# A change to a kernel

A Trainium2 kernel in Tile. Each change is traced through the code before it is run; then its result is given, and at the end why.

## The inputs

From the reference program:

~~~python
D_MODEL = 1024
BATCH = 1
SEQ = 128
DEPTH = 2
DEC_BATCH = 1
DEC_SEQ = 1024
PAST_LEN = 128
GRID_W = 64
HEAD_DIM = 64
BRANCH_WIDTH = D_MODEL // 2
A_HEADS = BRANCH_WIDTH // HEAD_DIM
A_KV_HEADS = A_HEADS // 4
A_GROUP = A_HEADS // A_KV_HEADS
B_GROUPS = 4
B_GROUP_WIDTH = BRANCH_WIDTH // B_GROUPS
POOL_WINDOWS = (2, 4, 8, 16)
C_HEADS = BRANCH_WIDTH // HEAD_DIM
C_WIDTH = C_HEADS * HEAD_DIM
NA_ROWS = 8
NA_COLS = 16
D_HEADS = 8
D_NOPE = 64
D_ROPE = 32
D_V = 64
D_WIDTH = D_HEADS * D_V
D_Q_LORA = 384
D_KV_LORA = 256
Q_BLOCK = 128
ROPE_THETA = 10000.0
EPS = 1e-6
N_EVEN = (DEPTH + 1) // 2
N_ODD = DEPTH // 2
EVEN_IN_SIZES = (A_HEADS * HEAD_DIM, A_KV_HEADS * HEAD_DIM, A_KV_HEADS * HEAD_DIM, BRANCH_WIDTH, BRANCH_WIDTH, BRANCH_WIDTH)
ODD_IN_SIZES = (C_WIDTH, C_WIDTH, C_WIDTH, C_WIDTH, D_Q_LORA, D_KV_LORA, D_ROPE, D_WIDTH)
EVEN_IN = sum(EVEN_IN_SIZES)
ODD_IN = sum(ODD_IN_SIZES)
kernel_name = 'hybrid_flow_prefix_trunk_step'
~~~

The reference program's inputs, by name, type and shape:

~~~text
x_prompt: float32 [1, 128, 1024]
x_sample: float32 [1, 1024, 1024]
cache_a_k: float32 [1, 1, 128, 2, 64]
cache_a_v: float32 [1, 1, 128, 2, 64]
cache_c_k: float32 [1, 1, 128, 8, 64]
cache_c_v: float32 [1, 1, 128, 8, 64]
cache_d_ckv: float32 [1, 1, 128, 256]
cache_d_kpe: float32 [1, 1, 128, 32]
c: float32 [1, 1024]
c_ctx: float32 [1024]
w_mod: float32 [2, 1024, 3072]
b_mod: float32 [2, 3072]
g_pre: float32 [2, 1024]
g_post: float32 [2, 1024]
w_in_e: float32 [1, 1024, 2304]
a_q_norm: float32 [1, 64]
a_k_norm: float32 [1, 64]
b_map: float32 [1, 4, 128, 128]
b_scale: float32 [1, 512]
w_out_e: float32 [1, 1024, 1024]
w_in_o: float32 [1, 1024, 3232]
c_rpb: float32 [1, 8, 15, 31]
d_q_norm: float32 [1, 384]
d_w_uq: float32 [1, 384, 768]
d_kv_norm: float32 [1, 256]
d_w_ukv: float32 [1, 256, 1024]
w_out_o: float32 [1, 1024, 1024]
~~~

## The kernel

This version passes the check below. Parts that the changes do not touch are left out, as marked.

~~~python
from contextlib import ExitStack
import concourse.bass as bass
import concourse.tile as tile
from concourse import mybir
F32 = mybir.dt.float32
F32R = mybir.dt.float32r
AF = mybir.ActivationFunctionType
ALU = mybir.AluOpType
AX = mybir.AxisListType
PSUM = bass.MemoryType.PSUM
DRAM = bass.MemoryType.DRAM
D = 1024
# ... lines 13 to 17 left out
def f32(ap):
    return ap.bitcast(F32)
def weave(main, fill, frac=1.0):
# ... lines 21 to 42 left out
class Kern:
    def __init__(self, nc, tc, I, O, es):
        self.nc, self.tc, self.I, self.O, self.es = nc, tc, I, O, es
# ... lines 46 to 48 left out
        self.ps = es.enter_context(tc.tile_pool(name="ps", bufs=1, space=PSUM))
        self.tmp = self.pnp = self.Gd = None
    def S(self, shape, dt=F32, name="s"):
        return self.slab.tile(shape, dt, tag="s", bufs=NS_SLAB, name=name)
    def W(self, shape, dt=F32, name="w"):
        return self.slab.tile(shape, dt, tag="w", bufs=NW_SLAB, name=name)
    def A(self, name="pa"):
        return self.ps.tile([128, 512], F32, tag="A", bufs=NA, name=name)
    def B(self, name="pb"):
        return self.ps.tile([128, 512], F32, tag="B", bufs=8 - NA, name=name)
    C = B
    def T(self, shape, dt=F32, tag="t", bufs=2):
        pool = self.pnp if self.pnp is not None and tag in ("hf", "xss", "xs2", "xd", "xr") else self.tmp
        return pool.tile(shape, dt, tag=tag, bufs=bufs, name=tag)
    def K(self, shape, dt=F32, name="k"):
        return self.cst.tile(shape, dt, tag=name, bufs=1, name=name)
# ... lines 65 to 70 left out
    def mm(self, out, l, r, st=True, sp=True):
        self.nc.tensor.matmul(out=out, lhsT=l, rhs=r, start=st, stop=sp)
# ... lines 73 to 76 left out
    def tr(self, out, in_):
        n = in_.shape[0]
        self.nc.tensor.transpose(out, in_, self.ident[0:n, 0:n])
    def dma(self, out, in_):
        self.nc.sync.dma_start(out=out, in_=in_)
    def acopy(self, out, in_, scale=None):
        if scale is None:
            self.nc.scalar.copy(out=out, in_=in_)
        else:
            self.nc.scalar.activation(out=out, in_=in_, func=AF.Copy, scale=scale)
    def vcopy(self, out, in_):
        self.nc.vector.tensor_copy(out=out, in_=in_)
    def vtt(self, out, a, b, op=ALU.mult):
        self.nc.vector.tensor_tensor(out=out, in0=a, in1=b, op=op)
    def ptt(self, out, a, b, op=ALU.mult):
        self.nc.gpsimd.tensor_tensor(out=out, in0=a, in1=b, op=op)
    def stt(self, out, a, s, b, op0=ALU.mult, op1=ALU.mult):
        self.nc.vector.scalar_tensor_tensor(out=out, in0=a, scalar=s, in1=b, op0=op0, op1=op1)
    def vts(self, out, a, s1, s2=None, op0=ALU.mult, op1=ALU.add):
        if s2 is None:
            self.nc.vector.tensor_scalar(out=out, in0=a, scalar1=s1, scalar2=None, op0=op0)
        else:
            self.nc.vector.tensor_scalar(out=out, in0=a, scalar1=s1, scalar2=s2, op0=op0, op1=op1)
# ... lines 100 to 106 left out
        nc, I = self.nc, self.I
# ... lines 108 to 114 left out
    def setup(self):
        nc, I = self.nc, self.I
        self.ident = self.K([128, 128], name="ident")
        self.dma(self.ident, I["k_ident"])
        self.gpre = self.K([128, 2, 8], name="gpre")
        self.dma(self.gpre, I["g_pre"].rearrange("l (k p) -> p l k", p=128))
        self.eps = self.K([128, 1], name="eps")
        nc.vector.memset(self.eps, EPS)
        self.ones = self.K([128, 32], name="ones")
        nc.vector.memset(self.ones, 1.0)
        self.sh = [self.K([128, 8, 2], name=f"sh{l}") for l in range(2)]
        self.sc = [self.K([128, 8, 2], name=f"sc{l}") for l in range(2)]
        self.ggrow = [self.K([128, 256], name=f"ggrow{l}") for l in range(2)]
        self.oneh = self.K([128, 2, 128], F32R, name="oneh")
    def setup2(self):
# ... lines 130 to 137 stand in the diff
        self.dma(dst, bass.AP(tensor=src.tensor, offset=src.offset, ap=[[n, 4], [0, 32], [1, n]]))
    def mod_block_load(self, kp):
        r = []
        for i in range(2):
            for h in range(2):
# ... lines 143 to 145 left out
                r.append(t)
        return r
    def mod_block(self, kp, wt):
        ps = self.C("modps")
# ... lines 150 to 156 left out
    def mod_block_end(self, kp, ps, mrow):
        self.tr(ps[:, 128:256], mrow)
        v = ps[:, 128:256].rearrange("p (j r) -> p j r", j=4)
        ks = slice(2 * kp, 2 * kp + 2)
# ... lines 161 to 163 left out
    def mod_ss(self, l):
        I = self.I
# ... lines 166 to 178 left out
        def fin():
            ps = box["ps"]
            bm = self.W([128, 512], name="bm")
            self.bcast_rows(bm, I["b_mod"][l], 512)
            mrow = self.W([128, 512], name="mrow")
            self.vtt(mrow, ps, bm, ALU.add)
            box["m"] = mrow
# ... lines 186 to 194 left out
        L = [(1, lambda: load(0))]
# ... lines 196 to 200 left out
    def mod_gate(self, l, al=None):
        I = self.I
        al = al or self.W
# ... lines 204 to 213 left out
        def fin():
            bm = al([128, 2, 256], name="bg")
            self.bcast_rows(bm[:, 0], I["b_mod"][l, 2048:3072], 256)
            self.bcast_rows(bm[:, 1], I["g_post"][l], 256)
            self.vtt(self.ggrow[l], box["ps"][:, 0:256], bm[:, 0], ALU.add)
            self.vtt(self.ggrow[l], self.ggrow[l], bm[:, 1])
        L = [(1, lambda: load(0))]
# ... lines 221 to 239 left out
    def prenorm_k(self, l, g, k, xn, hi, lo, veng=False):
# ... lines 241 to 243 left out
        hf = self.T([128, 384], tag="hf")
# ... lines 245 to 294 left out
        C = [slice(512 * n, 512 * n + 512) for n in range(2)]
# ... lines 296 to 308 left out
        def fin():
            s2 = box["s2"]
            ss = self.T([128, 1], tag="xss")
            self.vtt(ss, s2[:, 0:1], s2[:, 1:2], ALU.add)
            r = self.rstd(ss, D, [128, 1], "x")
            for n in range(2):
                self.stt(x[:, C[n]], box["y"][1][:, n], r, x[:, C[n]], ALU.mult, ALU.add)
                store(x[:, C[n]], C[n])
        L = []
# ... lines 318 to 328 left out
        def p1():
            s2 = box["s2"]
            ss = self.T([128, 1], tag="xss")
            self.vtt(ss, s2[:, 0:1], s2[:, 1:2], ALU.add)
            box["r"] = self.rstd(ss, D, [128, 1], "x")
        def p2():
            y, x = box["y"], box["x"]
            for n in range(2):
                self.stt(y[:, n], box["a"][n], box["r"], gg[:, n])
                c = slice(512 * n, 512 * n + 512)
                self.vtt(x[:, c], x[:, c], y[:, n], ALU.add)
            put(x, y.rearrange("p a b -> p (a b)"))
        return [(1, p0), (1, p1), (1, p2)]
class Chunk:
    def __init__(self, kn, src, n, kt=8, alloc="w", veng=False):
        self.veng = veng
        self.kn, self.src, self.n, self.kt = kn, src, n, kt
        self.al = kn.W if alloc == "w" else kn.S
# ... lines 347 to 349 left out
    def load1(self, i, al=None):
# ... lines 351 to 361 left out
    def load(self, al=None):
# ... lines 363 to 371 left out
class Stream:
    def __init__(self, chunks):
        self.c, self.nl, self.ns = chunks, 0, 0
    def need(self, i):
        while self.ns <= min(i, len(self.c) - 1):
            self._load(self.ns)
            self.c[self.ns].split()
            self.ns += 1
# ... lines 380 to 396 left out
    t1 = kn.T([128, nt, nh, 64], tag="t1")
# ... lines 398 to 410 left out
def layer0(kn):
    nc, I, O = kn.nc, kn.I, kn.O
# ... lines 413 to 415 left out
    p1 = kn.open_tmp("t0")
# ... lines 417 to 422 left out
        kn.xnorm(xn[t], kn.W([128, 1024], name="sqx"), xn[t])
# ... lines 424 to 428 left out
    kn.bm0 = kn.W([128, 4, 128], name="bm0")
# ... lines 430 to 490 left out
    wl = Stream([Chunk(kn, w_in[:, 0:256], 256, veng=True), Chunk(kn, w_in[:, 256:512], 256, veng=True)])
# ... lines 492 to 522 left out
    for c, w in rt.values():
        for i in range(2):
            kn.ptt(c[:, i], cs[:, i], w[:, i, None, :].to_broadcast([128, 8, 64]))
    wl.need(0)
    wl._load(1)
    kvg(6, range(9))
    kvg(7, range(9))
    p1.__exit__(None, None, None)
# ... lines 531 to 544 stand in the diff
        k = kn.T([128, 4, 2, 64], tag="k", bufs=3)
        kb[i] = k
        if i < 2:
# ... lines 548 to 556 left out
    def kv2(i):
        k = kb[i]
        c, w = rt["k"]
        if i < 2:
            rope_tok(kn, k, 4, 2, c[:, 0, 4 * i:4 * i + 4], c[:, 1, 4 * i:4 * i + 4], [k])
        else:
            kn.ptt(k[:, 0], k[:, 0], w[:, 0, None, :].to_broadcast([128, 2, 64]))
            kn.dma(O[2][0, 0], k[:, 0])
# ... lines 565 to 593 stand in the diff
        q = kn.T([128, 2, 4, 64], tag="q")[:, 0:nt]
        heads_rms(kn, ps.rearrange("p (t h d) -> p t h d", h=4, d=64), q, (nt, 4))
        outs = [Qs[2 * c + i][:, t:t + nt, :].rearrange("p t (h d) -> p t h d", h=2) for i in range(2)]
        if t < 8:
            rope_tok(kn, q, nt, 4, rt["q"][0][:, 0, t:t + nt], rt["q"][0][:, 1, t:t + nt], outs)
        else:
            for i in range(2):
                kn.ptt(outs[i][:, 0], q[:, 0, 2 * i:2 * i + 2], w[:, 0, None, :].to_broadcast([128, 2, 64]))
    def q_main(c):
        L = []
        for t0 in range(0, 9, 2):
            nt = min(2, 9 - t0)
            box = {}
            def g(t, k0, k1, t0=t0, nt=nt, box=box):
# ... lines 608 to 611 left out
                for k in range(k0, k1):
                    kn.mm3(box["b"][:, 256 * t:256 * t + 256], hTh[k][:, x], hTl[k][:, x], ch.hi(k), ch.lo(k), k == 0, k == 7)
                if k1 == 8 and t == nt - 1:
                    q_evac(c, t0, nt, box["b"])
            for t in range(nt):
                for k0, k1 in ((0, 3), (3, 6), (6, 8)):
                    L.append((330 * (k1 - k0), lambda t=t, k0=k0, k1=k1, g=g: g(t, k0, k1)))
        return L
    def q_alloc(c):
        for i in range(2):
            Qs[2 * c + i] = kn.S([128, 9, 128], name=f"Q{2 * c + i}")
    gl = []
    for g in range(4):
        gl += [("u", g, 1280 + 128 * g), ("gb", g, 1792 + 128 * g)]
# ... lines 626 to 635 stand in the diff
    q_alloc(1)
    fill = mods[2:]
    fill = fill[:4] + [(1, lambda: gs._load(0))] + fill[4:]
    fill.insert(-5, (1, lambda: gs.need(0)))
    weave(q_main(1), fill, 0.9)
    p1.__exit__(None, None, None)
    p2 = kn.open_tmp("t0b")
    kn.oTs = [dict(), dict()]
# ... lines 644 to 647 left out
    kn.vcopy(bmh, bmr)
    kn.vtt(bml, bmr, f32(bmh), ALU.subtract)
# ... lines 650 to 653 left out
    kn.dma(icn, bass.AP(tensor=src.tensor, offset=src.offset, ap=[[0, 128], [1, 64]]))
    kn.oTp = kn.W([128, 8, 128], name="oTp")
    def ch_main(i, evac):
        L = []
# ... lines 658 to 671 left out
    def pool_mixer(g, u, up, put):
        w = 2 << g
        box = {}
        def chain(src, n):
            cur, lo, hi = src, 0, n + 16
            for s in range(g + 1):
# ... lines 678 to 682 left out
                lo, hi, cur = a, b, nxt
# ... lines 684 to 716 left out
    units = [UnitA(kn, p, hf, Qs, KH, KL, V) for p in range(4) for hf in range(2)]
    for i, (kind, g, _) in enumerate(gl):
        fill = [(1, lambda i=i: gs.ahead(i))]
# ... lines 720 to 744 left out
            a, b = (0, 8) if i == 8 else (8, nm)
            fill += mods0[a:b]
        if i == 10:
# ... lines 748 to 754 stand in the diff
        f()
# ... lines 756 to 761 stand in the diff
        self.last = p == 3 and hf == 1
        self.early = False
    def mpiece(self, h, t, c):
        kn = self.kn
        if h == 0 and t == 0 and c == 0:
            self.mx = kn.K1([128, 2, 4, 3], name="mx0") if self.early else kn.T([128, 2, 4, 3], tag="mx")
        b = kn.B("mp")[:, 0:384]
        kn.mm(b, self.mlhs(h, t), self.mrhs(h, 384 * c, 384 * c + 384))
# ... lines 770 to 787 stand in the diff
        hts = [(h, t) for h in range(2) for t in range(4)]
        for h, t, c in [(h, t, c) for c in range(3) for h, t in hts] if early else [(h, t, c) for h, t in hts for c in range(3)]:
            L.append((self.mc, lambda h=h, t=t, c=c: self.mpiece(h, t, c)))
        return L + [(300, self.mprep)], [(220, lambda: self.mrows(0)), (220, lambda: self.mrows(1))]
    def scores(self, kt, h):
        kn = self.kn
        a = kn.A("st")
        ps = self.spasses(kt, h)
# ... lines 796 to 802 stand in the diff
            return
        if kt == 1:
            self.acc = kn.W([128, 2, 512], name="acc")
# ... lines 806 to 818 stand in the diff
        kn = self.kn
        R = ColSums(kn)
        def f0():
            g = self.gT()
            kn.vtt(g, g, self.pv)
        return [(1, f0), (440, lambda: R.sums(lambda h, c: self.acc[:, h, 256 * c:256 * c + 256])), (1, R.split),
                (1, lambda: None), (440, lambda: R.spread(self.gT()))]
class ColSums:
    def __init__(self, kn):
        self.kn = kn
    def sums(self, src):
        kn = self.kn
# ... lines 831 to 837 left out
    def half(self, i):
        c = slice(128 * i, 128 * i + 128)
        self.kn.nc.vector.reciprocal(out=self.R[:, c], in_=self.b[:, c])
    def split(self):
        kn = self.kn
# ... lines 843 to 845 left out
        kn.vtt(hl[:, 1], self.R, f32(hl[:, 0]), ALU.subtract)
    def spread(self, g):
        kn, hl = self.kn, self.hl
        b = kn.B("rb")
        for c in range(2):
# ... lines 851 to 856 stand in the diff
        fill, rows = units[i + 1].maxima() if i + 1 < len(units) else ([], [])
        other = (extra or {}).pop(i, [])
        if two and i + 2 < len(units):
            other = other + units[i + 2].prep()
        if not two and i + 1 < len(units):
            fill = ([] if i + 1 in skip else units[i + 1].prep() + [(4000, lambda: None)]) + merge(fill, other, 5)
        else:
            fill = merge(fill, other, 0) if fill else other
        main = []
        for kt in range(u.nkt):
            for h in range(2):
                main.append((220 * u.npass, lambda u=u, kt=kt, h=h: u.scores(kt, h)))
            if kt < 2 and tail:
                main.append(tail.pop(0))
            elif tail:
                main.append(tail.pop(0))
# ... lines 873 to 885 stand in the diff
        self.kv = p // 2
        self.Q, self.KH, self.KL, self.V = Qs[p], KH[self.kv], KL[self.kv], V
    def prep(self, alloc=None):
# ... lines 889 to 961 stand in the diff
    def s5():
        pv = kn.B("pvp")
        for p in range(4):
            for h in range(2):
                kv = p // 2
                kn.mm(pv[64 * h:64 * h + 64, 128 * p:128 * p + 128], Vp[:, 64 * kv:64 * kv + 64], X["P"][:, 2 * p + h])
        g = kn.oTp[:, 0:4, :]
        kn.vtt(g, g, v4(pv))
        Pv = X["P"].rearrange("p (c i h) q -> p c h i q", c=2, h=2)
        X["R"] = ColSums(kn)
# ... lines 972 to 979 stand in the diff
    def __init__(self, kn, l):
        self.kn, self.l, self.t = kn, l, {}
    def make(self, g, k, xn):
        if k not in self.t:
            self.t[k] = [self.kn.S([128, 1152], F32R, name=f"hT1{s}{k}") for s in "hl"]
        self.kn.prenorm_k(self.l, g, k, xn, self.hi(k, g), self.lo(k, g))
    def hi(self, k, g, a=0, b=384):
        return self.t[k][0][:, 384 * g + a:384 * g + b]
    def lo(self, k, g, a=0, b=384):
        return self.t[k][1][:, 384 * g + a:384 * g + b]
def outproj(kn, l, xsrc, put, store, ocs=None, last=None):
    box = [dict() for _ in range(9)]
# ... lines 992 to 1008 left out
    def run(wo, fills):
        for t in range(9):
# ... lines 1011 to 1023 left out
            if t == 8 and last:
                main, fin = kn.out_last(box[8], wo, (4, 5, 6, 7, 0, 1, 2, 3), gg[1], last)
                weave(main, pa + [(1, lambda: store(7, box[7]["x"]))], 0.9)
                return [(1, fin)]
# ... lines 1028 to 1030 left out
def attention_A(kn, units, Qs, KHp, KLp, Vp):
    I = kn.I
    kn.pn = kn.tc.tile_pool(name="pn", bufs=1)
    kn.pnp = kn.pn.__enter__()
    p3 = kn.open_tmp("t1")
    wo = Chunk(kn, I["w_out_e"][0], 1024, 8, "s")
    L = prompt_A(kn, Qs, KHp, KLp, Vp)
    side = {}
    for i, (u, kt) in enumerate(((0, 2), (1, 2), (2, 2), (5, 2), (6, 2), (6, 5), (7, 0), (7, 3))):
        side.setdefault((u, kt), []).append((1, lambda i=i: wo.load1(i)))
# ... lines 1041 to 1047 stand in the diff
    H = HT(kn, 1)
    xn = [None] * 9
    def put(t, x, y):
# ... lines 1051 to 1053 left out
    tail = run_units(kn, units, side, extra={0: kn.mod_gate(1, kn.S), 7: [(18000, lambda: None)] + pre})
    pg = lambda g, ks: [(350, lambda g=g, k=k: H.make(g, k, xn[3 * g:3 * g + 3])) for k in ks]
    mix = lambda ks: [a for k in ks for g in range(2) for a in pg(g, (k,))]
# ... lines 1057 to 1071 left out
    kn.cmask = kn.T([128, 64], tag="cmask", bufs=1)
    kn.dma(kn.cmask, I["k_cmask"])
    oc, tail, gd = layer1(kn, H, st, last + pg(2, range(8)))
# ... lines 1075 to 1077 left out
    L, tail, wo = layer1_latent(kn, H, gd, st, tail, pre, oc)
    tail = tail[:-1] + [(4000, lambda: None), tail[-1], (2000, lambda: None)] + L.prompt_norm()
    tail.insert(-1, (2000, lambda: None))
    for _, f in run(wo, {0: tail}):
# ... lines 1082 to 1086 left out
        self.kn, self.H, self.st, self.i = kn, H, st, i
    def atoms(self, evac, gs=(0, 1, 2)):
        kn, H = self.kn, self.H
        L = []
# ... lines 1091 to 1107 left out
        self.KL = [kn.S([128, 1152], F32R, name="cKL") for _ in range(2)]
        self.KLp = [kn.T([128, 128], F32R, tag=f"cKLp{h}", bufs=1) for h in range(2)]
# ... lines 1110 to 1119 left out
class NeighborPair:
    def __init__(self, kn, p, oc, sh):
        self.kn, self.p, self.oc, self.sh = kn, p, oc, sh
        self.KL, self.KLp = sh.KL, sh.KLp
# ... lines 1124 to 1126 left out
        kn, nc = self.kn, self.kn.nc
# ... lines 1128 to 1130 left out
        T = self.tab[h, part] = kn.W([128, 64 * n + 128], name="EZ"[part])
# ... lines 1132 to 1135 left out
        kn, nc = self.kn, self.kn.nc
        n = (14, 9)[part]
        T = self.tab[h, part]
# ... lines 1139 to 1144 left out
    def k_split(self, b, n, KH, KL, pool=False):
        kn = self.kn
        rs = [slice(64 * h, 64 * h + 64) for h in range(2)]
# ... lines 1148 to 1157 left out
        kn, p = self.kn, self.p
# ... lines 1159 to 1161 left out
        kn = self.kn
        self.KH = [kn.S([128, 1152], F32R, name="cKH") for _ in range(2)]
        self.KHp = [kn.T([128, 128], F32R, tag=f"cKHp{h}", bufs=1) for h in range(2)]
# ... lines 1165 to 1168 left out
        kn, p = self.kn, self.p
# ... lines 1170 to 1177 left out
        kn, p = self.kn, self.p
# ... lines 1179 to 1184 left out
        kn, p = self.kn, self.p
# ... lines 1186 to 1189 left out
        kn = self.kn
# ... lines 1191 to 1193 left out
        kn, p = self.kn, self.p
# ... lines 1195 to 1203 left out
        self.QP = [self.kn.S([128, 1152], F32R, name="cQP") for _ in range(2)]
    def q_evac(self, g, b):
        kn = self.kn
        c = slice(384 * g, 384 * g + 384)
        rs = [slice(64 * h, 64 * h + 64) for h in range(2)]
# ... lines 1209 to 1215 left out
        kn = self.kn
# ... lines 1217 to 1221 left out
        kn = self.kn
# ... lines 1223 to 1225 left out
        L = []
# ... lines 1227 to 1236 left out
        kn, nc = self.kn, self.kn.nc
        q = slice(128 * t, 128 * t + 128)
        QP, KH, KL = self.QP[h], self.KH[h], self.KL[h]
        mx = kn.T([128, 2], tag="cmx", bufs=4)
# ... lines 1241 to 1256 left out
        T = self.tab[h, 0 if edge else 1]
# ... lines 1258 to 1270 left out
        tiles = [(0, 128, 0)] + [(128 + 128 * i, 128, 1 + row0 // 2 + i) for i in range(4)]
# ... lines 1272 to 1275 left out
        kn = self.kn
# ... lines 1277 to 1290 left out
        kn = self.kn
# ... lines 1292 to 1295 left out
        for i, (_, _, vt) in enumerate(tiles):
# ... lines 1297 to 1299 left out
    def norm(self, hf):
        kn, nc, p = self.kn, self.kn.nc, self.p
        n = 4 if hf < 2 else 1
        g = self.G[:, 512 * hf:512 * hf + 512] if hf < 2 else kn.oTp[:, p, :]
        pv, sm = self.pv, self.sms[hf]
# ... lines 1305 to 1321 left out
    def attend(self, lag=2):
        kn = self.kn
        seq = [(t, h) for t in range(9) for h in range(2)]
        st, pts, L = {}, {}, []
# ... lines 1326 to 1333 left out
        def tr(n):
            pts[n] = self.st2(*st[n])
        def pv(n):
# ... lines 1337 to 1358 left out
def layer1(kn, H, st, fill0):
    oc = kn.dram.tile([9, 128, 8, 128], F32, name="oc")
    kn.oTp = kn.W([128, 8, 128], name="oTp1")
# ... lines 1362 to 1365 left out
    def pre(L, i, a=4, b=8):
# ... lines 1367 to 1374 left out
        L = proj(0).atoms(n.k_evac, (g,))
# ... lines 1376 to 1389 left out
    kn.Gd = [None] * 4
# ... lines 1391 to 1400 left out
    for p in range(4):
# ... lines 1402 to 1404 left out
        main, tail = n.attend()
# ... lines 1406 to 1416 left out
        fill = last_k + A + [(1, m.q_start)] + pre(proj(c + 1).atoms(m.q_evac), c + 1)
# ... lines 1418 to 1420 left out
        fill = merge(tab[0], tail) + [(1, m.silu)] + tab[1]
        V = pre(m.v_atoms(proj(c + 2)), c + 2)
        K = proj(c + 3).atoms(m.k_evac, (0, 1))
        K = [(1, m.k_start)] + K[:3] + [(1, lambda: st.need(c + 4))] + K[3:6] + [(1, lambda: st._load(c + 5))] + K[6:]
        weave(V + K, fill, 0.6)
        last_k = proj(c + 3).atoms(m.k_evac, (2,))
        for _ in range(2):
            last_k.pop(0)[1]()
class UnitD(Unit):
    npass = 3
    mc = 250
    def __init__(self, kn, p, hf, L):
        super().__init__(kn, p, hf, 4 + p, 96 ** -0.5)
        self.L = L
    def prep(self):
# ... lines 1436 to 1442 stand in the diff
    def fin(self):
        def put():
            t = slice(4 * self.hf, 4 * self.hf + 4)
            self.kn.dma(self.L.oc[t, :, 4 + self.p, :].rearrange("t p q -> p t q"), self.gT().rearrange("p (t q) -> p t q", q=128))
        return super().fin() + ([(1, put)] if self.p < 3 else [])
    def mlhs(self, h, t):
        return self.QH[0:96, h, 128 * t:128 * t + 128]
# ... lines 1450 to 1460 stand in the diff
    def __init__(self, kn, H):
        self.kn, self.H = kn, H
        self.kpe = kn.K1([128, 10, 32], name="kpe")
# ... lines 1464 to 1466 left out
        self.K = [{}, {}]
        self.V = [None, None]
        self.vp, self.vt = None, {}
    def setup(self):
        kn, nc, I = self.kn, self.kn.nc, self.kn.I
        qkw = kn.S([128, 640], name="qkw")
# ... lines 1473 to 1481 left out
    def alloc_K1(self, i):
# ... lines 1483 to 1486 left out
        d, c = self.K[1][x, (i - 1) % 2], self.K[0][x, 0]
        if i == 1 or i == 2:
            self.kn.nc.gpsimd.tensor_copy(out=d[64:96, :], in_=f32(c[64:96, :]))
        else:
            self.kn.acopy(d[64:96, :], f32(c[64:96, :]))
    def alloc_K(self, s, eng=None):
# ... lines 1493 to 1500 stand in the diff
        b = kn.B("kpT")
        for i in range(n):
            kn.tr(b[0:32, 128 * i:128 * i + 128], self.kpe[:, i0 + i, :])
        m = min(n, 9 - i0)
        c = slice(128 * i0, 128 * (i0 + m))
        if m > 0:
            kn.acopy(h0[64:96, c], b[0:32, 0:128 * m])
            kn.vtt(l0[64:96, c], b[0:32, 0:128 * m], f32(h0[64:96, c]), ALU.subtract)
        if m < n:
            kn.acopy(self.kpp[64:96, 0, :], b[0:32, 128 * m:128 * n])
            kn.vtt(self.kpp[64:96, 1, :], b[0:32, 128 * m:128 * n], f32(self.kpp[64:96, 0, :]), ALU.subtract)
    def kpe_copy(self, a, b):
        kn, K = self.kn, self.K[0]
# ... lines 1514 to 1522 left out
        kn = self.kn
# ... lines 1524 to 1530 left out
    def tok(self, t, ca, cb):
        kn, nc, O, H = self.kn, self.kn.nc, self.kn.O, self.H
# ... lines 1533 to 1542 left out
        def evac():
            a, b = box["a"]
            jk = box["q"] = kn.T([128, 384], tag="cqn", bufs=3)
            s1 = kn.T([128, 2], tag="s1")
            s2 = kn.T([128, 1], tag="s2")
# ... lines 1548 to 1581 left out
        main = [(840, lambda c0=c0, ch=ch, k0=k0: gemm(c0, ch, k0)) for c0, ch in ((0, ca), (1, cb)) for k0 in (0, 2, 4, 6)]
        return main, [(1000, lambda: None), (220, lambda: self.put_ckv(box["k"], 128 + 128 * t)), (330, tq)]
    def load_uk(self, p):
        kn, I = self.kn, self.kn.I
# ... lines 1586 to 1591 left out
    def load_uq(self, p, al=None):
        kn, I = self.kn, self.kn.I
# ... lines 1594 to 1597 left out
    def split_uk(self, p, al=None):
        kn = self.kn
# ... lines 1600 to 1606 left out
    def split_uq(self, p, al=None):
        kn = self.kn
        al = al or kn.W
        r = self.raw
        rv = r.rearrange("p k h c -> p (k h) c")
        for x in range(2):
            d = rv[:, :, 96:128].rearrange("p m (a x f) -> p m a x f", a=2, x=2)[:, :, :, x, :]
            s = rv[:, :, 64:96].rearrange("p m (a x f) -> p m a x f", a=2, x=2)[:, :, :, 1 - x, :]
            kn.vcopy(d, s)
        h_ = al([128, 3, 2, 128], F32R, name="uqh")
        l_ = al([128, 3, 2, 128], F32R, name="uql")
        kn.acopy(h_, r)
        kn.vtt(l_, r, f32(h_), ALU.subtract)
        self.w["q", p] = (h_, l_)
    def kstep(self, p, c0, n):
        kn = self.kn
        K = self.K[p % 2]
        hl = self.w["k", p]
        b = kn.B("dk")[:, 0:n]
# ... lines 1626 to 1634 stand in the diff
            lo = [self.Kp[:, 1, h, :] for h in range(2)]
        else:
            hi = [K["h", h][:, c0:c0 + n] for h in range(2)]
            lo = [K["l", h][:, c0:c0 + n] for h in range(2)]
        for h in range(2):
            kn.acopy(hi[h][0:64], b[64 * h:64 * h + 64])
        for h in range(2):
            kn.vtt(lo[h][0:64], b[64 * h:64 * h + 64], f32(hi[h][0:64]), ALU.subtract)
    def vstep(self, p, i):
        kn = self.kn
        hl = self.w["k", p]
        if self.vp != p:
            self.vp, self.V[p % 2] = p, kn.S([128, 9, 128], name="dV")
# ... lines 1648 to 1656 left out
        kn = self.kn
# ... lines 1658 to 1670 left out
        L = []
# ... lines 1672 to 1674 left out
    def q_gemm(self, p, h, hf, QH, QL):
        kn = self.kn
        wh, wl = self.w["q", p]
# ... lines 1678 to 1683 left out
        t1 = kn.T([128, 512], tag="dt1", bufs=1)
        kn.vtt(t1[64:128], b[64:128], self.rt[64:128, c])
        kn.vtt(t1[64:96], t1[64:96], t1[96:128], ALU.add)
        kn.nc.gpsimd.tensor_copy(out=QH[64:96, h], in_=t1[64:96])
        kn.ptt(QL[64:96, h], t1[64:96], f32(QH[64:96, h]), ALU.subtract)
    def prompt(self, p):
        kn, nc = self.kn, self.kn.nc
        X = {}
        v2 = lambda b: b[:, 0:256].rearrange("p (h q) -> p h q", h=2)
        def s0():
            wh, wl = self.w["q", p]
            b = kn.B("dqp")
            for h in range(2):
                for k in range(3):
                    kn.mm3(b[:, 128 * h:128 * h + 128], wh[:, k, h, :], wl[:, k, h, :], self.cqT(k, 0, 1024, 128),
                           self.cqT(k, 1, 1024, 128), k == 0, k == 2)
            X["K"], X["V"], Q = self.Kp, self.Vp, self.KQ[:, 2:4]
            X["Q"] = Q
            bv = v2(b)[0:96]
            kn.acopy(Q[0:96, 0], bv)
            kn.vtt(Q[0:96, 1], bv, f32(Q[0:96, 0]), ALU.subtract)
        def s1():
# ... lines 1706 to 1727 stand in the diff
        def s4():
            P, V = X["P"], X["V"]
            b = kn.B("dsum")
            for h in range(2):
                kn.mm(b[32 * h:32 * h + 32, 0:128], kn.ones, P[:, h])
# ... lines 1733 to 1736 left out
            pv = kn.B("dpvp")
            for h in range(2):
                kn.mm(pv[64 * h:64 * h + 64, 0:128], V[:, 64 * h:64 * h + 64], P[:, h])
# ... lines 1740 to 1747 left out
def layer1_latent(kn, H, gd, st, tail, pre, oc):
    nc, I, tc = kn.nc, kn.I, kn.tc
# ... lines 1750 to 1757 left out
    kn.pnp = None
# ... lines 1759 to 1763 left out
        kn.Gd[p] = None
    def load_gd(p):
        kn.Gd[p] = kn.W([128, 1024], name="gd")
        kn.dma(kn.Gd[p], gdr[p - 1])
    kn.pc = tc.tile_pool(name="l1c", bufs=1)
    kn.cst1 = kn.pc.__enter__()
    L = Latent(kn, H)
    L.oc = oc
    units = [UnitD(kn, p, hf, L) for p in range(4) for hf in range(2)]
# ... lines 1773 to 1776 left out
    al, L0 = kn.S, kn.W
    def load_rt():
        L.rt = kn.S([128, 1024], name="rtT")
        kn.dma(L.rt[64:128, :], I["k_ropet"])
    m, rows = units[0].maxima(True)
    for t in range(9):
        main, tr = L.tok(t, ca, cb)
        fill = []
# ... lines 1785 to 1811 left out
        for _, g in f:
# ... lines 1813 to 1817 left out
    L.psum = kn.T([128, 256], tag="psum", bufs=1)
# ... lines 1819 to 1828 left out
    for _, f in P1[:2] + rows:
        f()
    side, extra = {(0, 1): post0}, {7: [(18000, lambda: None)] + pre}
# ... lines 1832 to 1845 left out
    for i in range(8):
        u, kt = 6 + i // 4, 2 * (i % 4)
        side.setdefault((u, kt), []).append((1, lambda i=i: wo.load1(i)))
        side.setdefault((u, kt + 2), []).append((1, lambda i=i: wo.split1(i)))
    tail = run_units(kn, units, side, extra=extra, two=False, skip=(1,), frac=0.85)
    return L, tail, wo
def body(nc, tc, I, O):
    with ExitStack() as es:
        with tc.manual_schedule():
            kn = Kern(nc, tc, I, O, es)
            units, Qs, KHp, KLp, Vp = layer0(kn)
# ... lines 1857 to 1906 left out
    arrays, I = {}, {}
# ... lines 1908 to 1910 left out
        I[name] = nc.dram_tensor(f"in_{name}", a.shape, mybir.dt.from_np(a.dtype), kind="ExternalInput").ap()
# ... lines 1912 to 1916 left out
~~~

## The check

Each version is built for the chip and then run in the instruction-level simulator with its race detector on. The run must end, and the outputs must be finite and agree with the reference within bounds. A version can fail by a data race, a semaphore race, a deadlock, NaN or inf, wrong values, a read of memory that it has not written, or a refusal by the build. The simulator fills memory that was never written with NaN and refuses most reads of bytes that still belong to an earlier tile. Tile gives a tile its slot at its first write; tiles of one tag take their slots in the order in which the code first writes them, while other ready work may be reordered; a deadlock over slots is found when the kernel is built.

## Change 1, to the kernel above

~~~diff
--- before.py
+++ after.py
@@ -130,8 +130,8 @@
         oh = self.W([128, 2, 128], name="oh0")
         self.dma(oh, self.I["k_oneh"])
         self.vcopy(self.oneh, oh)
-        self.identr = self.K([128, 128], F32R, name="identr")
-        self.vcopy(self.identr, self.ident)
+        self.negid = self.K([128, 128], F32R, name="negid")
+        self.vts(self.negid, self.ident, -1.0)
     def sil(self, k):
         return self.silrep[:, k].rearrange("p a s -> p (a s)")
     def bcast_rows(self, dst, src, n):
@@ -531,14 +531,14 @@
     p1 = kn.open_tmp("t0a")
     kn.setup2()
     KH = [kn.S([128, 1152], F32R, name=f"KH{i}") for i in range(2)]
-    KL = [kn.S([66, 1152], F32R, name=f"KL{i}") for i in range(2)]
+    KL = [kn.S([65, 1152], F32R, name=f"KL{i}") for i in range(2)]
     V = kn.S([128, 9, 128], name="V")
     KHp = kn.K([128, 2, 128], F32R, name="KHp")
-    KLp = kn.K([66, 2, 128], F32R, name="KLp")
+    KLp = kn.K([65, 2, 128], F32R, name="KLp")
     Vp = kn.K([128, 128], name="Vp")
     for i in range(2):
-        nc.gpsimd.memset(f32(KL[i][64:66, :]), 1.0)
-    nc.gpsimd.memset(f32(KLp[64:66]), 1.0)
+        nc.gpsimd.memset(f32(KL[i][64:65, :]), 1.0)
+    nc.gpsimd.memset(f32(KLp[64:65]), 1.0)
     kn.dma(V[:, 0, :], I["cache_a_v"][0, 0].rearrange("p h d -> p (h d)"))
     kb = {}
     def kv1(i):
@@ -565,29 +565,24 @@
             kn.acopy(k[:, 1], nw[:, 2])
     def kv3(i):
         k, n = kb[i], 4 if i < 2 else 2
-        kh = kn.W([128, 4, 2, 2, 64], F32R, name="kh")
-        for v in range(2):
-            kn.acopy(kh[:, 0:n, v], k[:, 0:n, v, None, :].to_broadcast([128, n, 2, 64]))
-        kl = kn.W([128, 4, 2, 64], F32R, name="kl")
-        kn.vtt(kl[:, 0:n], k[:, 0:n], f32(kh[:, 0:n, :, 0, :]), ALU.subtract)
-        kb[i] = (kh, kl)
-    def kv4(i, v):
-        kh, kl = kb[i]
         b = kn.C("kT").rearrange("p (i q) -> p i q", i=4)
-        n = 4 if i < 2 else 2
         for t in range(n):
-            kn.tr(b[:, t], (f32(kh[:, t, v]) if v < 2 else f32(kl[:, t])).rearrange("p a d -> p (a d)"))
+            kn.tr(b[:, t], k[:, t].rearrange("p h d -> p (h d)"))
         if i < 2:
             put = [(slice(128 + 512 * i, 640 + 512 * i), slice(0, 4))]
         else:
             put = [(None, slice(0, 1)), (slice(0, 128), slice(1, 2))]
         for c, ts in put:
             bv = b[:, ts].rearrange("p t q -> p (t q)")
-            if v < 2:
-                kn.acopy(KHp[:, v] if c is None else KH[v][:, c], bv)
-            else:
-                for y in range(2):
-                    kn.vcopy(KLp[0:64, y] if c is None else KL[y][0:64, c], bv[64 * y:64 * y + 64])
+            hi = [KHp[:, v] if c is None else KH[v][:, c] for v in range(2)]
+            lo = [KLp[0:64, v] if c is None else KL[v][0:64, c] for v in range(2)]
+            rs = [slice(64 * v, 64 * v + 64) for v in range(2)]
+            for v in range(2):
+                kn.acopy(hi[v][rs[v]], bv[rs[v]])
+            for v in range(2):
+                kn.vtt(lo[v], bv[rs[v]], f32(hi[v][rs[v]]), ALU.subtract)
+            for v in range(2):
+                kn.acopy(hi[v][rs[1 - v]], bv[rs[v]])
     Qs = {}
     def q_evac(c, t, nt, ps):
         w = rt["q"][1]
@@ -626,10 +621,8 @@
     gl += [("ga", g, 768 + 128 * g) for g in range(4)]
     gs = Stream([Chunk(kn, w_in[:, c:c + 128], 128, veng=True) for _, _, c in gl])
     fill = [(1, lambda: kv1(0)), (500, lambda: kv1(2)), (500, lambda: kv1(1)), (800, lambda: kv2(0)), (800, lambda: kv2(2)),
-            (800, lambda: kv2(1)), (500, lambda: kv3(0)), (500, lambda: kv3(2)), (500, lambda: kv4(0, 0)),
-            (800, lambda: kv3(1)), (1, lambda: None)]
-    fill += [(500, lambda i=i, v=v: kv4(i, v)) for i, v in ((0, 1), (0, 2), (2, 0), (2, 1), (2, 2), (1, 0), (1, 1), (1, 2))]
-    fill.insert(-3, (500, lambda: wl.need(1)))
+            (800, lambda: kv2(1)), (500, lambda: None), (500, lambda: kv3(0)), (500, lambda: kv3(2)),
+            (500, lambda: None), (500, lambda: kv3(1)), (500, lambda: wl.need(1)), (1500, lambda: None)]
     mods = kn.mod_ss(1)
     q_alloc(0)
     weave(q_main(0), merge(fill, mods[:2], 6), 1.0)
@@ -748,7 +741,7 @@
             fill += units[0].prep(kn.W)
         if i == 11:
             f, rows = units[0].maxima()
-            fill += f + units[1].prep()[:1]
+            fill += f
         weave(ch_main(i, evac), fill, 0.9)
     p2.__exit__(None, None, None)
     for _, f in rows:
@@ -756,6 +749,7 @@
     return units, Qs, KHp, KLp, Vp
 class Unit:
     nkt = 9
+    wide = False
     def __init__(self, kn, p, hf, j, scale):
         self.kn, self.p, self.hf, self.j, self.scale = kn, p, hf, j, scale
         self.P = {}
@@ -770,18 +764,14 @@
         kn.nc.vector.tensor_reduce(out=self.mx[:, h, t, c:c + 1], in_=b, axis=AX.X, op=ALU.max)
     def mprep(self):
         kn = self.kn
-        m = kn.T([128, 2, 4], tag="m8")
-        kn.nc.vector.tensor_reduce(out=m, in_=self.mx, axis=AX.X, op=ALU.max)
-        ms = kn.T([128, 2, 4, 2], F32R, tag="ms")
-        kn.vts(ms[:, :, :, 0], m, -1.0)
-        kn.stt(ms[:, :, :, 1], m, -1.0, f32(ms[:, :, :, 0]), ALU.mult, ALU.subtract)
-        self.ms = ms
+        self.ms = kn.T([128, 2, 4], F32R, tag="ms")
+        kn.nc.vector.tensor_reduce(out=self.ms, in_=self.mx, axis=AX.X, op=ALU.max)
     def mrows(self, h):
         kn = self.kn
         b = kn.B("mT")
         for t in range(4):
-            kn.mm(b[0:2, 128 * t:128 * t + 128], self.ms[:, h, t, :], kn.identr)
-        kn.acopy(self.mdst(h), b[0:2])
+            kn.mm(b[0:1, 128 * t:128 * t + 128], self.ms[:, h, t:t + 1], kn.negid)
+        kn.acopy(self.mdst(h), b[0:1])
     def maxima(self, early=False):
         L = []
         self.early = early
@@ -796,7 +786,7 @@
         for i, (l, r) in enumerate(ps):
             kn.mm(a, l, r, i == 0, i == len(ps) - 1)
         if h == 0:
-            self.P[kt] = kn.W([128, 2, 512], name="P")
+            self.P[kt] = kn.T([128, 2, 512], tag="Px") if self.wide and kt in (4, 5) else kn.W([128, 2, 512], name="P")
         P = self.P[kt]
         kn.nc.scalar.activation(out=P[:, h], in_=a, func=AF.Exp, scale=self.scale)
         if h == 0:
@@ -806,13 +796,14 @@
             (kn.vtt if self.last else kn.ptt)(self.acc, self.P[0], P, ALU.add)
         elif kt > 1:
             (kn.vtt if self.last else kn.ptt)(self.acc, self.acc, P, ALU.add)
-    def pvs(self, kt):
-        kn = self.kn
-        if kt == 0:
-            self.pv = kn.C("pv")
-        P = self.P.pop(kt)
-        for h in range(2):
-            kn.mm(self.pv[64 * h:64 * h + 64, :], self.vst(kt, h), P[:, h, :], kt == 0, kt == self.nkt - 1)
+    def pvs(self, *kts):
+        kn = self.kn
+        for kt in kts:
+            if kt == 0:
+                self.pv = kn.C("pv")
+            P = self.P.pop(kt)
+            for h in range(2):
+                kn.mm(self.pv[64 * h:64 * h + 64, :], self.vst(kt, h), P[:, h, :], kt == 0, kt == self.nkt - 1)
     def gT(self):
         return self.kn.oT(self.j, 512 * self.hf, 512 * self.hf + 512)
     def fin(self):
@@ -851,6 +842,7 @@
             for x in range(2):
                 kn.mm(b[:, 256 * c:256 * c + 256], kn.oneh[:, c, :], hl[:, x], x == 0, x == 1)
         kn.vtt(g, g, b)
+PV_GROUPS = {3: (0, 1), 5: (2, 3), 8: (4, 5, 6)}
 def run_units(kn, units, side, frac=0.82, extra=None, two=True, skip=()):
     tail = []
     for i, u in enumerate(units):
@@ -873,13 +865,23 @@
             main += side.get((i, kt), [])
             if kt == u.nkt - 1:
                 main += rows
-            if kt >= 2:
-                main.append((860, lambda u=u, kt=kt: u.pvs(kt - 2)))
+            if kt in PV_GROUPS:
+                ks = PV_GROUPS[kt]
+                main.append((860 * len(ks), lambda u=u, ks=ks: u.pvs(*ks)))
         weave(main, fill, frac)
-        tail = [(860, lambda u=u: u.pvs(u.nkt - 2)), (860, lambda u=u: u.pvs(u.nkt - 1)), *u.fin()]
+        tail = [(1720, lambda u=u: u.pvs(7, 8)), (1, lambda: None), *u.fin()]
     return tail
+def split_heads(kn, b, QP, QM):
+    rs = [slice(64 * h, 64 * h + 64) for h in range(2)]
+    for h in range(2):
+        kn.acopy(QP[h][rs[h]], b[rs[h]])
+    for h in range(2):
+        kn.vtt(QP[h][rs[1 - h]], b[rs[h]], f32(QP[h][rs[h]]), ALU.subtract)
+    for h in range(2):
+        kn.acopy(QM[h], b[rs[h]])
 class UnitA(Unit):
     npass = 2
+    wide = True
     mc = 200
     def __init__(self, kn, p, hf, Qs, KH, KL, V):
         super().__init__(kn, p, hf, p, 64 ** -0.5)
@@ -889,73 +891,52 @@
         al = alloc or self.kn.S
         def p0():
             kn = self.kn
-            q = self.Q[:, 4 * self.hf:4 * self.hf + 4, :].rearrange("p t (h d) -> p t h d", h=2)
-            self.qs = kn.W([128, 4, 2, 2, 64], F32R, name="qs")
-            kn.acopy(self.qs[:, :, :, 0, :], q)
-            kn.vtt(self.qs[:, :, :, 1, :], q, f32(self.qs[:, :, :, 0, :]), ALU.subtract)
-        def p1(h):
-            kn = self.kn
             b = kn.B("qT")
             for t in range(4):
-                kn.tr(b[:, 128 * t:128 * t + 128], f32(self.qs[:, t, h]).rearrange("p a d -> p (a d)"))
-            if h == 0:
-                self.QP = al([128, 2, 512], F32R, name="QP")
-                self.QM = al([66, 2, 512], F32R, name="QM")
-            kn.acopy(self.QP[:, h], b)
-        def p2():
-            self.kn.acopy(self.QM[0:64], f32(self.QP[0:64]))
-        return [(1, p0), (900, lambda: None), (440, lambda: p1(0)), (440, lambda: p1(1)), (400, p2)]
+                kn.tr(b[:, 128 * t:128 * t + 128], self.Q[:, 4 * self.hf + t, :])
+            self.QP = al([128, 2, 512], F32R, name="QP")
+            self.QM = al([65, 2, 512], F32R, name="QM")
+            split_heads(kn, b, [self.QP[:, h] for h in range(2)], [self.QM[0:64, h] for h in range(2)])
+        return [(440, p0), (800, lambda: None)]
     def mlhs(self, h, t):
         return self.QP[:, h, 128 * t:128 * t + 128]
     def mrhs(self, h, a, b):
         return self.KH[:, a:b]
     def mdst(self, h):
-        return self.QM[64:66, h]
+        return self.QM[64:65, h]
     def spasses(self, kt, h):
         c = slice(128 * kt, 128 * kt + 128)
-        return [(self.KH[:, c], self.QP[:, h, :]), (self.KL[0:66, c], self.QM[0:66, h, :])]
+        return [(self.KH[:, c], self.QP[:, h, :]), (self.KL[0:65, c], self.QM[0:65, h, :])]
     def vst(self, kt, h):
         return self.V[:, kt, 64 * self.kv:64 * self.kv + 64]
 def prompt_A(kn, Qs, KHp, KLp, Vp):
     nc = kn.nc
     X = {}
     v4 = lambda b: b.rearrange("p (h q) -> p h q", q=128)
-    def s0():
-        qs = X["qs"] = kn.S([128, 8, 2, 64], F32R, name="qsp")
+    def s1():
+        X["QP"] = kn.S([128, 8, 128], F32R, name="QPp")
+        X["QM"] = kn.S([65, 8, 128], F32R, name="QMp")
+        X["ms"] = kn.T([128, 8], F32R, tag="msp", bufs=1)
+        b = v4(kn.B("qTp"))
         for p in range(4):
-            q = Qs[p][:, 8, :].rearrange("p (h d) -> p h d", h=2)
-            kn.acopy(qs[:, 2 * p:2 * p + 2, 0, :], q)
-            kn.vtt(qs[:, 2 * p:2 * p + 2, 1, :], q, f32(qs[:, 2 * p:2 * p + 2, 0, :]), ALU.subtract)
-    def s1(i):
-        if i == 0:
-            X["QP"] = kn.S([128, 8, 128], F32R, name="QPp")
-            X["QM"] = kn.S([66, 8, 128], F32R, name="QMp")
-            X["m"] = kn.T([128, 8], tag="mp8", bufs=1)
-        b = v4(kn.B("qTp"))
-        for h in range(4):
-            kn.tr(b[:, h], f32(X["qs"][:, 4 * i + h]).rearrange("p a d -> p (a d)"))
-        hs = slice(4 * i, 4 * i + 4)
-        kn.acopy(X["QP"][:, hs], b)
-        kn.vcopy(X["QM"][0:64, hs], f32(X["QP"][0:64, hs]))
+            kn.tr(b[:, p], Qs[p][:, 8, :])
+        QP, QM = (X[x].rearrange("p (a h) q -> p a h q", h=2) for x in ("QP", "QM"))
+        split_heads(kn, b, [QP[:, :, h] for h in range(2)], [QM[0:64, :, h] for h in range(2)])
     def s2(i):
         b = v4(kn.B("mpp"))
         for h in range(4):
             kn.mm(b[:, h], X["QP"][:, 4 * i + h], KHp[:, i])
-        nc.vector.tensor_reduce(out=X["m"][:, 4 * i:4 * i + 4], in_=b, axis=AX.X, op=ALU.max)
-        if i == 1:
-            ms = X["ms"] = kn.T([128, 8, 2], F32R, tag="msp", bufs=1)
-            kn.vts(ms[:, :, 0], X["m"], -1.0)
-            kn.stt(ms[:, :, 1], X["m"], -1.0, f32(ms[:, :, 0]), ALU.mult, ALU.subtract)
+        nc.vector.tensor_reduce(out=X["ms"][:, 4 * i:4 * i + 4], in_=b, axis=AX.X, op=ALU.max)
     def s3(i):
         b = v4(kn.B("mTp"))
         for h in range(4):
-            kn.mm(b[0:2, h], X["ms"][:, 4 * i + h], kn.identr)
-        kn.acopy(X["QM"][64:66, 4 * i:4 * i + 4], b[0:2])
+            kn.mm(b[0:1, h], X["ms"][:, 4 * i + h:4 * i + h + 1], kn.negid)
+        kn.acopy(X["QM"][64:65, 4 * i:4 * i + 4], b[0:1])
     def s4(i):
         b = v4(kn.B("sp"))
         for h in range(4):
             kn.mm(b[:, h], KHp[:, i], X["QP"][:, 4 * i + h], True, False)
-            kn.mm(b[:, h], KLp[0:66, i], X["QM"][0:66, 4 * i + h], False, True)
+            kn.mm(b[:, h], KLp[0:65, i], X["QM"][0:65, 4 * i + h], False, True)
         if i == 0:
             X["P"] = kn.S([128, 8, 128], name="Pp")
         nc.scalar.activation(out=X["P"][:, 4 * i:4 * i + 4], in_=b, func=AF.Exp, scale=64 ** -0.5)
@@ -972,8 +953,8 @@
         X["R"].sums(lambda h, c: Pv[:, c, h])
     def s7():
         X["R"].spread(kn.oTp[:, 0:4, :].rearrange("p j q -> p (j q)"))
-    L = [(1, s0)]
-    for c, f in ((440, s1), (220, s2), (220, s3), (440, s4)):
+    L = [(440, s1)]
+    for c, f in ((220, s2), (220, s3), (440, s4)):
         L += [(c, lambda f=f, i=i: f(i)) for i in range(2)]
     return L + [(600, s5), (1, lambda: X["R"].split()), (440, s7)]
 class HT:
@@ -1041,7 +1022,7 @@
         side.setdefault((u, kt + 3), []).append((1, lambda i=i: wo.split1(i)))
     for i, a in enumerate(L):
         side.setdefault((3 + i // 6, 2 + i % 6), []).append(a)
-    for _, f in units[1].prep()[1:]:
+    for _, f in units[1].prep():
         f()
     x1 = kn.dram.tile([1152, 1024], F32, name="x1")
     xin = lambda t: I["x_sample"][0][128 * t:128 * t + 128, :] if t < 8 else I["x_prompt"][0]
@@ -1436,7 +1417,7 @@
         L = self.L
         def f(h):
             if h == 0:
-                self.QH = self.kn.S([98, 2, 512], F32R, name="QH")
+                self.QH = self.kn.S([97, 2, 512], F32R, name="QH")
                 self.QL = self.kn.W([96, 2, 512], F32R, name="QL")
             L.q_gemm(self.p, h, self.hf, self.QH, self.QL)
         return [(300, lambda h=h: f(h)) for h in range(2)]
@@ -1450,11 +1431,11 @@
     def mrhs(self, h, a, b):
         return self.L.K[self.p % 2]["h", h][0:96, a:b]
     def mdst(self, h):
-        return self.QH[96:98, h]
+        return self.QH[96:97, h]
     def spasses(self, kt, h):
         c = slice(128 * kt, 128 * kt + 128)
         Kh, Kl = self.L.K[self.p % 2]["h", h], self.L.K[self.p % 2]["l", h]
-        return [(Kh[0:96, c], self.QH[0:96, h, :]), (Kl[0:98, c], self.QH[0:98, h, :]), (Kh[0:96, c], self.QL[0:96, h, :])]
+        return [(Kh[0:96, c], self.QH[0:96, h, :]), (Kl[0:97, c], self.QH[0:97, h, :]), (Kh[0:96, c], self.QL[0:96, h, :])]
     def vst(self, kt, h):
         return self.L.V[self.p % 2][:, kt, 64 * h:64 * h + 64]
 class Latent:
@@ -1493,8 +1474,8 @@
         kn, nc = self.kn, self.kn.nc
         for h in range(2):
             self.K[s]["h", h] = kn.S([96, 1152], F32R, name=f"dKh{s}{h}")
-            self.K[s]["l", h] = kn.S([98, 1152], F32R, name=f"dKl{s}{h}")
-            (eng or nc.vector).memset(f32(self.K[s]["l", h][96:98, :]), 1.0)
+            self.K[s]["l", h] = kn.S([97, 1152], F32R, name=f"dKl{s}{h}")
+            (eng or nc.vector).memset(f32(self.K[s]["l", h][96:97, :]), 1.0)
     def kpe_rows(self, i0, n):
         kn = self.kn
         h0, l0 = self.K[0]["h", 0], self.K[0]["l", 0]
@@ -1626,9 +1607,9 @@
         for k in range(2):
             kn.mm3(b, hl[:, 0, k, 0], hl[:, 1, k, 0], self.ckT(k, 0, c0, n), self.ckT(k, 1, c0, n), k == 0, k == 1)
         if c0 >= 1152:
-            self.KQ = kn.W([98, 4, 2, 128], F32R, name="dKQ")
+            self.KQ = kn.W([97, 4, 2, 128], F32R, name="dKQ")
             self.Kp = self.KQ[:, 0:2]
-            kn.nc.vector.memset(f32(self.Kp[96:98]), 1.0)
+            kn.nc.vector.memset(f32(self.Kp[96:97]), 1.0)
             for h in range(2):
                 kn.vcopy(self.Kp[64:96, :, h, :], f32(self.kpp[64:96]))
             hi = [self.Kp[:, 0, h, :] for h in range(2)]
@@ -1706,22 +1687,19 @@
             b = v2(kn.B("dmp"))
             for h in range(2):
                 kn.mm(b[:, h], X["Q"][0:96, 0, h], X["K"][0:96, 0, h])
-            m = kn.T([128, 2], tag="dm2")
-            nc.vector.tensor_reduce(out=m, in_=b, axis=AX.X, op=ALU.max)
-            ms = X["ms"] = kn.T([128, 2, 2], F32R, tag="dms")
-            kn.vts(ms[:, :, 0], m, -1.0)
-            kn.stt(ms[:, :, 1], m, -1.0, f32(ms[:, :, 0]), ALU.mult, ALU.subtract)
+            X["ms"] = kn.T([128, 2], F32R, tag="dms")
+            nc.vector.tensor_reduce(out=X["ms"], in_=b, axis=AX.X, op=ALU.max)
         def s2():
             b = v2(kn.B("dmT"))
             for h in range(2):
-                kn.mm(b[0:2, h], X["ms"][:, h], kn.identr)
-            kn.acopy(X["Q"][96:98, 0], b[0:2])
+                kn.mm(b[0:1, h], X["ms"][:, h:h + 1], kn.negid)
+            kn.acopy(X["Q"][96:97, 0], b[0:1])
         def s3():
             b = v2(kn.B("dsp"))
             K, Q = X["K"], X["Q"]
             for h in range(2):
                 kn.mm(b[:, h], K[0:96, 0, h], Q[0:96, 0, h], True, False)
-                kn.mm(b[:, h], K[0:98, 1, h], Q[0:98, 0, h], False, False)
+                kn.mm(b[:, h], K[0:97, 1, h], Q[0:97, 0, h], False, False)
                 kn.mm(b[:, h], K[0:96, 0, h], Q[0:96, 1, h], False, True)
             P = X["P"] = kn.T([128, 2, 128], tag="dPp", bufs=1)
             nc.scalar.activation(out=P, in_=b, func=AF.Exp, scale=96 ** -0.5)
~~~

### Trace

1. The diff, in order:
   - `identr` becomes `negid` (F32R, -1 on the diagonal).
   - `KL`, `KLp` shrink from 66 to 65 rows, and the memsets cover row 64.
   - `kv3` transposes raw `k` and splits from PSUM; `kv4` and W tiles `kh`, `kl` go.
   - The `fill` list is shortened, with `wl.need(1)` before its last entry.
   - `units[1].prep` moves wholly to `attention_A`.
   - `mprep` reduces straight into F32R `ms` `[128,2,4]`; `mrows` writes one row.
   - `P[4]`, `P[5]` of UnitA use T tag `Px`.
   - `pvs` takes groups through `PV_GROUPS`; the tail changes.
   - `split_heads` is new, used by UnitA and `prompt_A`, whose list goes from 12 to 10 entries.
   - UnitD, Latent and the latent prompt go from 98 to 97 rows.

2. `negid`: `self.vts(self.negid, self.ident, -1.0)` has `s2` None, so it is a plain multiply. `ident` is loaded by DMA in `setup`, before `setup2`. Every printed user of `identr` is rewritten. Whether an omitted line uses the old name is not visible.

3. K split, i=0: n=4, and each `k[:, t]` is `[128, 2*64]`, so `b[:, t]` holds head 0 in rows 0:64 and head 1 in 64:128. For v=1, `hi[1][64:128]` gets rounded K. `lo[1]` is `KL[1][0:64, c]`, the difference. `hi[1][0:64]` then gets rounded K again. Both halves of `KH[v]` hold the high part and `KL[v]` holds the low part. Columns for i=0 are 128:640 and for i=1 are 640:1152. For i=2, t=0 goes to `KHp`, `KLp` and t=1 to columns 0:128. All 1152 columns are written. The low row 64 is written by the memset, disjoint from 0:64.

4. Does `kv3` read a recycled `k`? Three tiles under `tag="k", bufs=3` serve i=0,1,2, so none is overwritten. `kv2(0)`, `kv2(2)`, `kv2(1)` all stand before their `kv3`. `wl.need(1)` is inside the weave with `q_main(0)`, ahead of `q_main(1)`. The shorter list closes with all three `kv3` present.

5. Q split: for h=0, `QP` rows 0:64 are high and 64:128 low; for h=1 the halves swap. `KH` has the same high part in both halves, so KH·QP gives kh·qh + kh·ql for either head. `QM[0:64]` is qh and meets `KL`, giving kl·qh. The product terms match the former ones. The difference instruction has one PSUM and one SBUF input, so the limit of one PSUM tensor input on the Vector engine holds. All starts are partitions 0 or 64.

6. Max row: `ms` is the rounded max, and multiplying by -1 gives row 64 of `QM` or row 96 of `QH`. Does losing the second row change results? The shift is the same number for every key of a query, in `KL[0:65]` over all kt. Both `acc` and `pv` use the same P, so a rounded shift cancels in the ratio. The exponent's argument exceeds zero by at most the rounding of the max and the low products that `mpiece` leaves out, so overflow does not arise. This closes.

7. Is a reduce writing F32R refused? The operation is `ALU.max`, which accumulates no sum, and the input is PSUM fp32 or SBUF fp32. Nothing printed shows a check against it. The stationary operand in `mrows` has one column, output `b[0:1, ...]` with 128 columns. The Trainium skill gives no lower limit on stationary columns, and nothing printed shows one; this remains a residual risk for the build.

8. Readers of narrowed tiles: `KL[0:65]` with `QM[0:65]`, `KLp[0:65]`, `Kl[0:97]` with `QH[0:97]`, `K[0:97,1,h]` with `Q[0:97,0,h]`. Row 96 of `Kp` is memset 1.0 and row 96 of `Q` comes from `s2`. `mlhs` reads 0:96 only. No row without a writer is read.

9. PV groups, nine key tiles: (0,1) at kt 3, (2,3) at 5, (4,5,6) at 8, (7,8) in the tail. Each kt is popped once, start is at 0 and stop at 8. At kt 3 `scores(3)` is already appended, and each group's P exists. The tail has 2 + 5 = 7 entries, as before, so `tail[:-1]` and `tail[-1]` in the caller keep their meaning. For UnitA, pops run at kt 0 to 6. `f0` pops at kt 2 and `sums` at kt 3, while the new `pv` bank is first written at the end of kt 3, after the old one was read by `f0`.

10. Slots of tag w. UnitA: at kt 3, P0 to P3 plus the old and new `acc` give 6; formerly 5, but the `qs` tile is gone. At kt 8, W holds P6, P7, P8 and `acc`. UnitD is not wide: kt 3 gives 6, and kt 8 gives P4 to P8 plus `acc`, also 6, against 5 before. Can exp(8) wait for a slot that PV(4) frees? PV(4) needs P4, already written, and sits on TensorE behind `scores(8)`, which needs A banks, plus woven fill. A cycle would need `NW_SLAB` to be short by this one slot and fill in between depending on ScalarE. `NW_SLAB` and much of the D side work are left out, so the printed lines show no cycle.

11. `Px`: `bufs=2` at 4096 bytes per partition, 8 KiB in pool `t1`. kt 4 takes one and kt 5 the other; both are read by `pvs(4,5,6)` at kt 8 and by the `acc` add, before the next unit's kt 4. Order is by dependencies. The total of pools open beside `t1` cannot be formed.

12. Slots of tag s in `prompt_A`: `qsp` is gone. In unit 3 the old list held `qsp`, `QPp`, `QMp`; the new one ends at (3,7) with `QPp`, `QMp`, `Pp`, three again. `s1` transposes `Qs[p][:, 8]` into PSUM before the first write of `QPp`, so `Qs[0]` and `Qs[1]` can be released without waiting on the new tile. The heads are indexed `2p+h` through `(a h)`, which matches `KHp[:, i]` for heads 4i to 4i+3. `s5` is at (4,3), after `s4(1)` at (4,2). The output `oTp` is read later.

13. `units[1].prep()` in `attention_A` runs before `run_units`, where its maxima are in unit 0's fill. `QP`, `QM` exist by then. Unit 0's `ms` is read by `rows` after `p2.__exit__`; the next pool opens later and its first writes wait for those reads as accesses tracked by the slot release.

14. Weighing: values, rows and grouping are consistent. The riskiest new access is the later PV read with five P tiles alive in UnitD. It likely closes as far as printed: PV(4) follows the scores matmuls, `rows` and woven fill on TensorE, and its operands are already written. Residual risks are slot shortage, the 8 KiB of `Px`, and a build rule on the one-column F32R operand. The forecast is that the version would pass.

Verdict before the run: it passes the check (chance of passing: 74 in 100).

### Result

The version deadlocked.

~~~text
DeadlockException: Deadlock detected!
Tile srow_4267 (needed by I-4268, InstReciprocal from kernel.py::831) is waiting for a slot of tag 'srow' (without tag= or offset=, a tile's tag is its name) of pool 't1' (bufs=1); all of that tag's slots are held by srow_4247.
Tile mp_4280 (needed by I-4281, InstMatmult from kernel.py::72) is waiting for a slot of tag 'B' of pool 'ps' (bufs=5); all of that tag's slots are held by mp_4269, mp_4277, pv_4272, sum_4242, sum_4262.
If the tiles on a line above must be live at the same time, raise bufs= for their tag or give some of them another tag.
  line 1891, in kernel: with tile.TileContext(nc) as tc:
~~~

## Trying a fix

`sums` and `split` share one `srow` slot. The reciprocal in `half` (I-4268) needs srow_4267 while srow_4247 is held. The `prompt_A` list fell from 12 to 10 entries, so `(3 + i // 6, 2 + i % 6)` moves `s5`, with its own `sums`, from (4,5) to (4,3). There unit 3's tail has just popped its `sums` at kt 3, and its `split`, the reader of srow_4247, comes only at kt 4. The second reciprocal thus stands on VectorE before the work that frees its slot. The banks sum_4242, sum_4262, pv_4272, mp_4269 and mp_4277 likely stay held as a consequence, so mp_4280 waits too. One repair is to put the prompt's `sums` after the unit's `split`. Two empty entries in `L` restore the old places of every later step and need no space.

~~~diff
--- before.py
+++ after.py
@@ -954,5 +954,5 @@
     def s7():
         X["R"].spread(kn.oTp[:, 0:4, :].rearrange("p j q -> p (j q)"))
-    L = [(440, s1)]
+    L = [(1, lambda: None), (440, s1), (1, lambda: None)]
     for c, f in ((220, s2), (220, s3), (440, s4)):
         L += [(c, lambda f=f, i=i: f(i)) for i in range(2)]
~~~

With 12 entries, `s1` lands at (3,3), `s4` at (4,3) and (4,4), `s5` at (4,5), the prompt's `split` at (4,6) after the unit's `spread`, and `s7` at (4,7), as in the passing kernel. The one `srow` slot is then free before its second use. No tile is added. The remaining risk is a fault that this one hid, above all six live W tiles in UnitD at kt 3 and kt 8, whose limit `NW_SLAB` is not printed. Passing is likelier than not. Chance of passing: 74 in 100.

The patched version passed the check.

The run confirms that the two empty entries close the deadlock and that the W tiles in UnitD cause no other; it does not show how many of them are live at once, since a write may also wait for a slot. Nothing was run on a chip. The patch cures the fault for the check: each later prompt step returns to its place before the change. It gives up only the shortened placement in `prompt_A`, keeps the other lines of the change, and adds no dependency. That the held banks were a consequence rested in part on left-out lines.

## Why change 1 failed

The rule that decides is that inside `tc.manual_schedule()` a tile under a tag with one slot may not be first written, in the order of the code, ahead of the last reader of the tile before it on the same engine. The slot count comes from the message, the reader from the subtract in `split`. Before the change, `s0` and the second `s1` held `s5` back until after the unit's split.

On a chip. The build stops while the instructions are being ordered, so no program exists and nothing reaches a chip.

The trace in hindsight. Steps 9 and 12 held the two halves and never joined them. Step 9 wrote "`f0` pops at kt 2 and `sums` at kt 3", and step 12 wrote "`s5` is at (4,3)". Both are right. Of the new placement, step 12 checked only s slots and the order of `s5` after `s4(1)`, and left other shared tiles aside.

The printed code was enough to raise the alarm: one `ColSums` class serves both callers, the tail pop precedes `side`, and split reads `self.R` one kt later. The slot count of `srow` itself stands only in the message.

Step 10's "against 5 before" holds for kt 3 only. By its way of counting, UnitD at kt 8 formerly held P6, P7, P8 and `acc`, which is 4 W tiles, so its growth there is 2. The patched version passed with these tiles, so the deadlock over them that step 10 weighed did not arise. Step 9's unchanged tail length was true but did not cover the shortened prompt list.

To carry over. When a change shortens a list whose entries are placed by index, recompute the slot of every entry. Compare allocate and last-read positions with the other user of each shared helper's tiles, here the two `ColSums` lifetimes in one unit.
